# A change to a kernel

A Trainium2 kernel in raw Bass. Each change is traced through the code before it is run; then its result is given, and at the end why.

## The inputs

From the reference program:

~~~python
D_MODEL = 1024
BATCH = 1
SEQ = 256
DEPTH = 2
DEC_BATCH = 8
DEC_SEQ = 8
PAST_LEN = 1024
PAGE_SIZE = 128
N_A_LAYERS = DEPTH // 2
N_B_LAYERS = DEPTH - N_A_LAYERS
H_A = 8
DK_A = D_MODEL // (2 * H_A)
DV_A = D_MODEL // H_A
QK_W = H_A * DK_A
V_W = H_A * DV_A
IN_A_W = 2 * QK_W + 2 * V_W + 2 * H_A
CHUNK = 64
H_B = 8
HD_B = D_MODEL // H_B
QB_W = H_B * HD_B
BLOCK = 256
TOPK = 3
Q_BLOCK = 64
D_FF = 4 * D_MODEL
ALPHA = (2.0 * DEPTH) ** 0.25
BETA = (8.0 * DEPTH) ** -0.25
LN_EPS = 1e-5
F32 = jnp.float32
kernel_name = "yoco_mlstm_moba_decoder_step"
_drawn_inputs = setup_inputs
def setup_inputs(seed: int = 0) -> dict:
    key = jax.random.key(seed)
    ks = jax.random.split(key, 20)
    nrm = jax.random.normal
    n_pages = PAST_LEN // PAGE_SIZE
    n_used = DEC_BATCH * n_pages
    n_pool = (5 * n_used + 3) // 4
    page_table = jax.random.permutation(ks[0], n_pool)[:n_used].reshape(DEC_BATCH, n_pages).astype(jnp.int32)
    x_prompt = nrm(ks[1], (BATCH, SEQ, D_MODEL), F32)
    x_sample = nrm(ks[2], (DEC_BATCH, DEC_SEQ, D_MODEL), F32)
    state_C = 0.5 * nrm(ks[3], (N_A_LAYERS, DEC_BATCH, H_A, DK_A, DV_A), F32)
    state_n = nrm(ks[4], (N_A_LAYERS, DEC_BATCH, H_A, DK_A), F32)
    state_m = nrm(ks[5], (N_A_LAYERS, DEC_BATCH, H_A), F32)
    cache_k = nrm(ks[6], (n_pool, PAGE_SIZE, H_B, HD_B), F32)
    cache_v = nrm(ks[7], (n_pool, PAGE_SIZE, H_B, HD_B), F32)
    in_scale = jnp.concatenate([jnp.ones((2 * QK_W,), F32), jnp.full((V_W,), BETA, F32),
                                jnp.ones((V_W + 2 * H_A,), F32)]) * (D_MODEL ** -0.5)
    w_in_a = nrm(ks[8], (N_A_LAYERS, D_MODEL, IN_A_W), F32) * in_scale
    b_gate_a = jnp.concatenate([0.1 * nrm(ks[9], (N_A_LAYERS, H_A), F32),
                                3.0 + jax.random.uniform(ks[10], (N_A_LAYERS, H_A), F32, 0.0, 3.0)], axis=-1)
    w_out_a = nrm(ks[11], (N_A_LAYERS, V_W, D_MODEL), F32) * (V_W ** -0.5 * BETA)
    w_q_b = nrm(ks[12], (N_B_LAYERS, D_MODEL, QB_W), F32) * (D_MODEL ** -0.5)
    w_out_b = nrm(ks[13], (N_B_LAYERS, QB_W, D_MODEL), F32) * (QB_W ** -0.5 * BETA)
    kv_scale = jnp.concatenate([jnp.ones((QB_W,), F32), jnp.full((QB_W,), BETA, F32)]) * (D_MODEL ** -0.5)
    w_kv = nrm(ks[14], (D_MODEL, 2 * QB_W), F32) * kv_scale
    w_up = nrm(ks[15], (DEPTH, D_MODEL, D_FF), F32) * (D_MODEL ** -0.5)
    w_down = nrm(ks[16], (DEPTH, D_FF, D_MODEL), F32) * (D_FF ** -0.5 * BETA)
    ln_g = 1.0 + 0.02 * nrm(ks[17], (DEPTH, 2, D_MODEL), F32)
    ln_b = 0.02 * nrm(ks[18], (DEPTH, 2, D_MODEL), F32)
    return {"x_prompt": x_prompt, "x_sample": x_sample, "state_C": state_C, "state_n": state_n,
            "state_m": state_m, "cache_k": cache_k, "cache_v": cache_v, "page_table": page_table,
            "w_in_a": w_in_a, "b_gate_a": b_gate_a, "w_out_a": w_out_a, "w_q_b": w_q_b,
            "w_out_b": w_out_b, "w_kv": w_kv, "w_up": w_up, "w_down": w_down,
            "ln_g": ln_g, "ln_b": ln_b}
def setup_inputs(seed=0):
    import zlib
    import numpy as np
    out = dict(_drawn_inputs(seed))
    spreads = {}
    factors = {}
    for name, (base, spread) in spreads.items():
        noise = np.random.default_rng([zlib.crc32(name.encode()), seed]).standard_normal(out[name].shape)
        drawn = base * np.exp(spread * noise) if base else spread * noise
        out[name] = jnp.asarray(drawn.astype(out[name].dtype))
    for name, factor in factors.items():
        out[name] = (out[name] * factor).astype(out[name].dtype)
    return out
~~~

## The kernel

This version passes the check below. Parts that the changes do not touch are left out, as marked.

~~~python
import numpy as np
import concourse.bass as bass
from concourse import mybir
from contextlib import ExitStack
F32 = mybir.dt.float32
F32R = mybir.dt.float32r
I32 = mybir.dt.int32
ALU = mybir.AluOpType
ACT = mybir.ActivationFunctionType
AX = mybir.AxisListType
DM = 1024
NC8 = DM // 128
# ... lines 13 to 23 left out
EPS = 1e-5
QSCALE = 128.0 ** -0.5
Q_QK, Q_O, Q_V, Q_WOA, Q_MLP0, Q_WQ, Q_WK, Q_WV, Q_WOB, Q_MLP1, N_QUADS = 0, 1, 2, 3, 4, 12, 13, 14, 15, 16, 24
# ... lines 27 to 29 left out
NT = 8 * N_QUADS
TW = T + 2
RAW, SPL = 4, 4
K_FIRST = 2
# ... lines 34 to 38 left out
    ident = np.eye(128, dtype=np.float32)
# ... lines 40 to 75 left out
def bcast(ap, axis, n):
    v = ap.unsqueeze(axis)
    shape = list(v.shape)
    shape[axis] = n
    return v.to_broadcast(shape)
class Own:
    def __init__(self, eng, sem):
        self.eng, self.sem, self.n, self.shift = eng, sem, 0, 0
# ... lines 84 to 92 left out
    before = sum(1 for x in range(q) if (x in ACT_QUADS) == mine and x not in SUM_QUADS)
    return (0 if mine else 1), 8 * before + t % 8 + 1
def build(nc, x_prompt, x_sample, state_C, state_n, state_m, cache_k, cache_v, page_table,
# ... lines 96 to 99 left out
    with ctx:
        at = [nc.sbuf_base + (-nc.sbuf_base) % 64]
        top = nc.sbuf_usable_end
        def put(name, shape, dt=F32, where=at):
            size = 4 * int(np.prod(shape[1:]))
            t = nc.alloc_sbuf_tensor_at(name, shape, dt, offset=where[0])
            where[0] += size + (-size) % 32
            assert where[0] <= top, (name, where[0], top)
            return t
# ... lines 109 to 114 left out
        WL = [put(f"w_lo{i}", [128, 8, 128], F32R) for i in range(SPL)]
        X = put("x", [128, NC8, T])
        xh_at = at[0]
        XH = put("x_hi", [128, NC8, TW], F32R)
        XL = put("x_lo", [128, NC8, TW], F32R)
        qk_at = [at[0]]
        hh_at = at[0]
# ... lines 122 to 130 left out
        FR = [put(f"fm{i}", [128, T]) for i in range(2)]
        fs_at = at[0]
        FS = [put(f"sq{i}", [128, T]) for i in range(2)]
# ... lines 134 to 137 left out
        ident, ones, bmask = base[:, 0:128], base[:, 128:256], base[:, 256:264]
        bmask4 = base[:, 264:268]
        lnT = put("ln_cols", [128, 64])
# ... lines 141 to 152 left out
        phase = at[0]
# ... lines 154 to 156 left out
        E = [put(f"decay{i}", [128, 448], F32, a) for i in range(2)]
        W = [put(f"weight{i}", [128, 448], F32, a) for i in range(3)]
# ... lines 159 to 161 left out
        WGL = put("wg_lo", [128, 8, 128], F32R, ewk)
# ... lines 163 to 193 left out
        b_ = [phase]
        KT = [put(f"k_turned{i}", [128, H, 256], F32, b_) for i in range(2)]
        pt_at = [phase]
        PT = [put(f"probs_turned{i}", [128, 16, 128], F32, pt_at) for i in range(2)]
        raw_at = [raw2_at]
        page = [put(f"page{i}", [128, DM], F32, w_) for i, w_ in enumerate([b_] * 4 + [raw_at] * 4)]
        var = put("ln_var", [128, T], F32, lt_at)
        sd = put("ln_std", [128, T], F32, lt_at)
        ev = put("ln_eps_row", [128, T], F32, lt_at)
        tmp = put("ln_tmp", [128, T], F32, lt_at)
        h1_at = [phase]
        HH.append(put("h_hi1", [128, NC8, T], F32R, h1_at))
        HL.append(put("h_lo1", [128, NC8, T], F32R, h1_at))
        pr = [b_[0]]
        L = [put(f"logits{i}", [128, 2, PAGES * PG], F32, b_) for i in range(2)]
# ... lines 209 to 218 stand in the diff
        sm = put("soft_small", [128, 2, 56], F32, b_)
        rs = put("ln_rstd", [128, T], F32, b_)
        nmu = put("ln_neg_mu", [128, T], F32, b_)
# ... lines 222 to 228 stand in the diff
        def sem(name):
            return ctx.enter_context(nc.semaphore(name))
        s_raw = [sem(f"raw_loaded{i}") for i in range(RAW)]
        s_hi, s_lo, s_mm = sem("w_hi_split"), sem("w_lo_split"), sem("tile_done")
        s_ev = [sem("act_emptied"), sem("dve_emptied")]
        s_xr = sem("x_chunk_final")
# ... lines 235 to 240 left out
        s_xt, s_xh, s_xl, s_xf = sem("x_turned"), sem("x_hi_done"), sem("x_lo_done"), sem("x_copied")
# ... lines 242 to 252 left out
        s_nc = sem("n_col_in")
        s_sp, s_D, s_E, s_W = sem("mS_done"), sem("decay_log"), sem("decay_exp"), sem("weights_done")
# ... lines 255 to 267 stand in the diff
        s_to = [sem(f"turn_out{i}") for i in range(2)]
        s_pS, s_pmx, s_pex, s_pnm, s_pT, s_pTc, s_pV, s_pA = [
# ... lines 270 to 277 left out
        s_kA, s_kD, s_ptt, s_ptc, s_xhp, s_on, s_ot, s_ao = [
# ... lines 279 to 283 left out
        SCORE_BANK = (4, 7, 5, 6)
        OWN_BANK, TURN_BANK = (1, 0), ((2, 3, 0, 2), (2, 1, 3, 0))
# ... lines 286 to 323 left out
        def wsrc(u):
            q, j = u // 4, u % 4
            c = 256 * j
            for m, first in enumerate((Q_MLP0, Q_MLP1)):
# ... lines 328 to 330 left out
                        return lhs_k(w_up[m][:, 1024 * g + c:1024 * g + c + 256])
                    return lhs_k(w_down[m][1024 * g:1024 * g + 1024, c:c + 256])
# ... lines 333 to 344 stand in the diff
                if RPREV[u] >= 0:
                    sp.wait_ge(s_lo, 2 * RPREV[u] + 2)
                sp.dma_start(raw[RBUF[u]][:, :, :], wsrc(u)).then_inc(s_raw[RBUF[u]], 16)
            sp.dma_start(base[:, :], c_base).then_inc(s_base, 16)
            for i in range(4):
                c = slice(256 * i, 256 * i + 256)
                sp.dma_start(XS[:, 0:2, c], x_prompt[0][:, c].rearrange("(t p) c -> p t c", p=128)).then_inc(s_x[i], 16)
            load_unit(0)
            sp.dma_start(m0, state_m[0].rearrange("b h -> h b"), allow_slow_non_contiguous=True).then_inc(s_m0, 16)
            sp.dma_start(bg[0:8, :], b_gate_a[0:1, 0:8].rearrange("a h -> h a"), allow_slow_non_contiguous=True).then_inc(s_m0, 16)
            sp.dma_start(bg[32:40, :], b_gate_a[0:1, 8:16].rearrange("a h -> h a"), allow_slow_non_contiguous=True).then_inc(s_m0, 16)
            load_unit(1)
            sp.dma_start(cml[:, :], c_mlstm).then_inc(s_ml, 16)
            sp.dma_start(sel[:, :], c_sel).then_inc(s_ml, 16)
            load_unit(2)
            load_unit(3)
            sp.dma_start(lnN[0:32, :], ln_g.rearrange("l w (c p) -> (l w c) p", p=128)).then_inc(s_ln, 16)
            sp.dma_start(lnN[32:64, :], ln_b.rearrange("l w (c p) -> (l w c) p", p=128)).then_inc(s_ln, 16)
            sp.dma_start(n0[:, :], state_n[0].rearrange("b h k -> b (h k)")).then_inc(s_n0, 16)
            sp.dma_start(table[:, :], page_table.rearrange("b p -> (b p)").unsqueeze(0)).then_inc(s_tab, 16)
# ... lines 365 to 370 left out
            sp.wait_ge(s_mt, 1)
            sp.dma_start(row_scratch[:, :], R[2][:, :]).then_inc(s_mbw, 16)
            load_unit(7)
            sp.wait_ge(s_mbw, 16)
            for h in range(H):
                sp.dma_start(MB[h][:, :], row_scratch[h:h + 1, :].to_broadcast([128, T])).then_inc(s_mb, 16)
            for u in range(8, 4 * Q_WQ + 4):
                load_unit(u)
            sp.wait_ge(s_co, 16 * 8)
            sp.wait_ge(s_po, 16 * 4)
            sp.dma_start(cat[:, :], c_attn).then_inc(s_at, 16)
            sp.wait_ge(s_tab, 16)
            def load_page(g):
                cache, index = (cache_k, g) if g < NPG else (cache_v, g - NPG)
                number = sp.value_load(table[0:1, index:index + 1], min_val=0, max_val=cache_k.shape[0] - 1)
                if g >= RING:
                    sp.wait_ge(s_used, g - RING + 1)
# ... lines 388 to 394 left out
            sp.wait_ge(s_mm, 8 * Q_WQ)
            pages(0, 4)
            sp.wait_ge(s_lo, 8 * Q_WQ + 8)
            pages(4, 8)
            load_unit(4 * Q_WK + 2)
            load_unit(4 * Q_WK + 3)
            pages(8, 22)
            load_unit(4 * Q_WV)
            pages(22, 30)
            load_unit(4 * Q_WV + 1)
            pages(30, 40)
            load_unit(4 * Q_WV + 2)
            pages(40, NPG + 9)
            load_unit(4 * Q_WV + 3)
            pages(NPG + 9, NPG + 19)
            load_unit(4 * Q_WOB)
            pages(NPG + 19, NPG + 28)
# ... lines 412 to 425 stand in the diff
            def dense(t, hi, lo, chunk_ready=None, width=T, bank_free=None):
                before = 2 if t < 8 * Q_MLP0 + 2 else 4
# ... lines 428 to 433 left out
                for k in range(8):
# ... lines 435 to 438 left out
                    last = mm(out, WL[t % SPL][:, k, :], hi[:, k, 0:width], start=False, stop=(k == 7))
                last.then_inc(s_mm, 1)
# ... lines 441 to 446 left out
            def turn3(bank, src):
                nc.tensor.transpose(bank[:, 0:128], src[:, 0:128], ident)
                nc.tensor.transpose(bank[:, 128:256], src[:, 128:256], ident)
                return nc.tensor.transpose(bank[0:64, 256:384], src[:, 256:320], ident)
            def gates(k):
                if k == 0:
                    pe.wait_ge(s_gl, 1)
                pe.wait_ge(s_xl, k + 1)
                mm(ps[5][:, 0:T], WGH[:, k, :], XH[:, k, 0:T], start=(k == 0), stop=False)
                mm(ps[5][:, 0:T], WGH[:, k, :], XL[:, k, 0:T], start=False, stop=False)
                last = mm(ps[5][:, 0:T], WGL[:, k, :], XH[:, k, 0:T], start=False, stop=(k == 7))
                if k == 7:
                    last.then_inc(s_gp, 1)
# ... lines 460 to 463 left out
            for n in range(8):
# ... lines 465 to 473 left out
                bank = x_bank(n)
# ... lines 475 to 485 left out
            for k in range(8):
                last = mm(out, WL[0][:, k, :], XH[:, k, 0:T], start=False, stop=(k == 7))
# ... lines 488 to 494 left out
            for j in range(4):
                last = nc.tensor.transpose(ps[7][:, 352 + 8 * j:360 + 8 * j], n0[:, 128 * j:128 * j + 128],
# ... lines 497 to 508 left out
            for j in range(4):
                s = sel[:, j * 128:(j + 1) * 128]
                mm(ps[7][:, 64 + 64 * j:128 + 64 * j], s, atr[:, :], start=True, stop=True)
                last = mm(ps[7][:, 320 + 8 * j:328 + 8 * j], s, ael, start=True, stop=True)
# ... lines 513 to 547 left out
            def numerator(h):
                j, r, w, bank = h // 2, slice(64 * (h % 2), 64 * (h % 2) + 64), W[h % 3], ps[6 + h % 2]
# ... lines 550 to 582 left out
            def state_step(n):
# ... lines 584 to 589 left out
                if 2 <= n < 6:
# ... lines 591 to 594 left out
                    for half in range(2):
# ... lines 596 to 598 left out
                        for c in range(4):
                            h, k0 = 2 * j + c // 2, 128 * j + 32 * c
                            last = mm(c_bank(j, half)[32 * c:32 * c + 32, :], wsK[rows, 2, k0:k0 + 32],
                                      Vm[rows, h, :, :].rearrange("p b v -> p (b v)"), start=True, stop=True,
                                      skip_group_check=True)
                        last.then_inc(s_cp, 1)
# ... lines 605 to 627 left out
            def ln_stats(l):
                pe.wait_ge(s_st, 6 * l + 6)
                mm(ps[2][:, 0:T], ones, A1[:, :], start=True, stop=False)
                mm(ps[3][:, 0:T], ones, A2[:, :], start=True, stop=False)
                pe.wait_ge(s_xr, 8 * l + 8)
# ... lines 633 to 638 stand in the diff
                        t = 8 * (q0 + i) + n
                        if i == 0 and n == 0:
                            first_dense(t, l)
                        elif kind == "u":
                            dense(t, XH, XL, None, TW)
                        else:
                            if n == 0:
                                pe.wait_ge(s_hl, hl0 + 8 * g + 8)
# ... lines 647 to 652 stand in the diff
                dense(8 * Q_WQ + n, XH, XL, None, TW)
            def p_scores(h):
                if h >= 1:
# ... lines 656 to 658 left out
            def p_turn(h):
# ... lines 660 to 663 left out
                nc.tensor.transpose(ps[3][:, 0:128], pl[:, 0:128], ident)
                nc.tensor.transpose(ps[3][:, 128:256], pl[:, 128:256], ident)
                nc.tensor.transpose(ps[3][:, 256:384], pl[:, 256:384], ident).then_inc(s_pT, 1)
# ... lines 667 to 684 left out
            def turn_page(P):
                pe.wait_ge(s_in[P % RING], 16 * (P // RING + 1))
                for half in range(2):
                    k = 2 * (P % 2) + half
                    slot_free(P // 2, k)
                    bank = slot_bank(P // 2, k)
                    for j in range(4):
                        h = 4 * half + j
                        last = nc.tensor.transpose(bank[:, 128 * j:128 * j + 128],
                                                   page[P % RING][:, 128 * h:128 * h + 128], ident)
                    last.then_inc((s_half, s_used)[half], 1)
            def own_scores(p):
                slot_free(p, 4)
                for G in range(2):
                    for a_ in range(2):
                        for j in range(4):
                            h, c = 4 * a_ + j, 128 * G + 64 * a_
                            last = mm(slot_bank(p, 4)[32 * j:32 * j + 32, c:c + 64],
# ... lines 703 to 705 left out
            def k_extra(p):
                n, odd = divmod(p - K_FIRST, 2)
# ... lines 708 to 716 left out
            def score_pair(pair):
# ... lines 718 to 726 left out
                for a_ in range(2):
                    for j in range(4):
                        last = mm(ps[SCORE_BANK[2 * a_ + r // 2]][32 * j:32 * j + 32,
# ... lines 730 to 733 left out
            def probs_turn(G):
# ... lines 735 to 737 left out
                for a_ in range(2):
                    last = nc.tensor.transpose(ps[OWN_BANK[G]][0:64, 128 * a_:128 * a_ + 128], PO[:, G, a_, :], ident)
                last.then_inc(s_ptt, 1)
                for c in range(4):
# ... lines 742 to 745 left out
                    for i in range(4):
                        m = 4 * c + i
                        pe.wait_ge(s_ex, 10 * G + 2 + m // 2 + 1)
                        last = nc.tensor.transpose(ps[TURN_BANK[G][c]][:, 128 * i:128 * i + 128],
# ... lines 750 to 753 left out
            def own_values(G):
                pe.wait_ge(s_ptc, 5 * G + 1)
                pe.wait_ge(s_tv, 8)
                for bb in range(4):
                    for a_ in range(2):
                        for j in range(4):
                            h, c = 4 * a_ + j, 256 * (bb % 2) + 128 * a_
                            last = mm(o_bank(G, bb)[32 * j:32 * j + 32, c:c + 128],
# ... lines 762 to 764 left out
            def page_values(G, q):
# ... lines 766 to 770 left out
                for a_ in range(2):
                    for j in range(4):
                        h, c = 4 * a_ + j, 256 * (bb % 2) + 128 * a_
                        last = mm(o_bank(G, bb)[32 * j:32 * j + 32, c:c + 128],
# ... lines 775 to 780 left out
            def v_turn(n):
# ... lines 782 to 784 left out
                turn3(ps[2 + n % 2], FR[n % 2]).then_inc(s_tp, 1)
            def out_turn(G, half):
                pe.wait_ge(s_on, 2 * G + half + 1)
                for bb in (2 * half, 2 * half + 1):
                    for a_ in range(2):
                        c = 256 * (bb % 2) + 128 * a_
                        last = nc.tensor.transpose(o_bank(G, bb)[:, c:c + 128], ON[G][:, bb, a_, :], ident)
                last.then_inc(s_ot, 1)
# ... lines 793 to 822 left out
                    p_step(q // 3)
            out_turn(1, 1)
# ... lines 825 to 838 stand in the diff
            own = Own(act, s_a)
            split_upto = [0]
            def split(t):
# ... lines 842 to 846 left out
                A(WH[t % SPL][:, :, :], raw[RBUF[u]][:, :, 128 * (t % 2):128 * (t % 2) + 128], ACT.Copy)\
                    .then_inc(s_hi, 1)
                split_upto[0] = t + 1
            def split_to(t):
                while split_upto[0] <= min(t, NT - 1):
# ... lines 852 to 863 left out
            A(WGH[:, :, 32:40], wgraw[:, :, 8:16], ACT.Copy).then_inc(s_gh, 1)
            for n in range(8):
                act.wait_ge(s_xt, n + 1)
                A(XH[:, n, 0:T], x_bank(n)[:, 0:T], ACT.Copy).then_inc(s_xh, 1)
                if n < 2:
                    A(X[:, n, :], x_bank(n)[:, 0:T], ACT.Copy).then_inc(s_xfa, 1)
            split_to(3)
            def rows_log():
                act.wait_ge(s_gabs, 1)
                own(A(R[2][:, :], R[2][:, :], ACT.Exp, scale=-1.0))
                A(R[2][:, :], R[2][:, :], ACT.Ln, bias=1.0).then_inc(s_gln, 1)
            def rows_exp():
                act.wait_ge(s_mt, 1)
                A(R[1][:, :], R[1][:, :], ACT.Exp, scale=-1.0).then_inc(s_emn, 1)
# ... lines 878 to 914 left out
            def normalised(h):
# ... lines 916 to 918 left out
                r, bank, d = slice(64 * (h % 2), 64 * (h % 2) + 64), ps[6 + h % 2], rd[h % 2]
# ... lines 920 to 958 left out
            def squared(l, n):
                act.wait_ge(s_xr, 8 * l + n + 1)
                if n >= 2:
                    act.wait_ge(s_st, 6 * l + max(n - 2, 1))
                A(FS[n % 2][:, :], X[:, n, :], ACT.Square).then_inc(s_sqd, 1)
            def rstd(l):
                act.wait_ge(s_var, l + 1)
                own(A(rs[:, :], var[:, :], ACT.Ln))
                A(rs[:, :], rs[:, :], ACT.Exp, scale=-0.5).then_inc(s_rs, 1)
            def prompt_state_out():
                act.wait_ge(s_np, 1)
                A(npr[:, :], ps[5][0:1, :], ACT.Copy)
                A(Wst[:, :], ps[4][:, :], ACT.Copy).then_inc(s_nadd, 1)
# ... lines 972 to 976 left out
            def mlp(l, q0, hl0):
                for i, (kind, g) in enumerate(MLP_ORDER):
                    for n in range(8):
# ... lines 980 to 998 left out
                        else:
                            split_to(t + 4)
                            if i == 7 and l == 0:
# ... lines 1002 to 1009 stand in the diff
                if n == 0:
                    gain_bias(0)
                x_rounded(0, n)
                squared(0, n)
# ... lines 1014 to 1020 left out
            def kv_out(i):
                bank = slot_bank(K_FIRST + 2 * i + 1, 4)
# ... lines 1023 to 1025 left out
                A(KO[i % 2][:, 0:2, :], bank[:, 0:256].rearrange("p (t c) -> p t c", t=2), ACT.Copy)
                A(KO[i % 2][0:64, 2, :], bank[0:64, 256:384], ACT.Copy).then_inc(s_tc, 1)
# ... lines 1028 to 1032 left out
            def kvq(i):
# ... lines 1034 to 1038 left out
                A(to, UK[i % 2][:, :], ACT.Identity, bias=cb[:, t % 4:t % 4 + 1],
                  scale=QSCALE if i < 8 else 1.0).then_inc(s_ev[0], 1)
# ... lines 1041 to 1046 left out
            def p_exp(h):
                act.wait_ge(s_pmx, h + 1)
                pl, st = PL[h % 2], pst[:, 8 * h:8 * h + 8]
# ... lines 1050 to 1064 left out
            def q_lay(G):
# ... lines 1066 to 1068 left out
                for bb in range(4):
                    ins = A(QZ[G][:, :, bb, 8 * bb:8 * bb + 8],
# ... lines 1071 to 1078 left out
            def k_extra(p):
                n, odd = divmod(p - K_FIRST, 2)
# ... lines 1081 to 1107 left out
            def out_copy(G, half):
                act.wait_ge(s_ot, 2 * G + half + 1)
                for bb in (2 * half, 2 * half + 1):
                    b = 4 * G + bb
                    src = ps[4 + 2 * G + bb // 2][:, 256 * (bb % 2):256 * (bb % 2) + 256]\
                        .rearrange("p (h r) -> p h r", h=8)[:, :, 8 * bb:8 * bb + 8]
                    ins = A(AO[:, :, 8 * b:8 * b + 8], src, ACT.Copy)
                ins.then_inc(s_ao, 1)
# ... lines 1116 to 1142 left out
            for n in range(8):
                A(HH[0][:, n, 0:TP], AT[:, n, :], ACT.Copy).then_inc(s_xhp, 1)
# ... lines 1145 to 1147 left out
            for n in range(8):
                A(HH[0][:, n, TP:T], AO[:, n, :], ACT.Copy).then_inc(s_xh, 1)
            for n in range(8):
                t = 8 * Q_WOB + n
                split_to(t + 4)
                if n == 0:
                    gain_bias(2)
# ... lines 1155 to 1173 stand in the diff
            V = nc.vector
            own = Own(dve, s_d)
            split_upto = [0]
# ... lines 1177 to 1181 left out
            def split_to(t):
                while split_upto[0] <= min(t, NT - 1):
# ... lines 1184 to 1186 left out
            def x_rest(n):
# ... lines 1188 to 1190 left out
                V.tensor_tensor(XL[:, n, 0:T], x_bank(n)[:, 0:T], XH[:, n, 0:T].bitcast(F32), ALU.subtract)\
                    .then_inc(s_xl, 1)
            def x_copy(n):
                V.tensor_copy(X[:, n, :], x_bank(n)[:, 0:T]).then_inc(s_xf, 1)
# ... lines 1195 to 1212 left out
            V.scalar_tensor_tensor(R[2][:, :], R[1][:, :], -1.0, R[1][:, :], ALU.mult, ALU.max).then_inc(s_gabs, 1)
# ... lines 1214 to 1316 left out
            def residual(l, t, scale):
                n = t % 8
                dve.wait_ge(s_mm, t + 1)
                if scale is None:
                    ins = V.tensor_tensor(X[:, n, :], X[:, n, :], dense_bank(t)[:, 0:T], ALU.add)
                else:
                    ins = V.scalar_tensor_tensor(X[:, n, :], X[:, n, :], scale, dense_bank(t)[:, 0:T],
# ... lines 1324 to 1333 left out
            def state(n):
# ... lines 1335 to 1345 left out
                if n >= 3:
                    j = n - 3
                    for half in range(2):
                        dve.wait_ge(s_cp, 2 * j + half + 1)
                        for bb in range(4):
                            b = 4 * half + bb
                            ins = V.scalar_tensor_tensor(C0[:, j, b, 0:128], C0[:, j, b, 0:128], aeP[:, j, b:b + 1],
                                                         c_bank(j, half)[:, 128 * bb:128 * bb + 128], ALU.mult, ALU.add)
                        ins.then_inc(s_cadd, 1)
# ... lines 1355 to 1366 left out
            def stats(l):
                dve.wait_ge(s_lnp, 2 * l + 1)
                own(V.tensor_scalar(nmu[:, :], ps[2][:, 0:T], -1.0 / DM, None, ALU.mult))
                own(V.tensor_tensor(tmp[:, :], nmu[:, :], nmu[:, :], ALU.mult))
                if l % 2:
                    own(V.scalar_tensor_tensor(ev[:, :], var[:, :], EPS, var[:, :], ALU.mult, ALU.mult))
                dve.wait_ge(s_lnp, 2 * l + 2)
                own(V.scalar_tensor_tensor(var[:, :], ps[3][:, 0:T], 1.0 / DM, tmp[:, :], ALU.mult, ALU.subtract))
                if l % 2:
                    V.scalar_tensor_tensor(var[:, :], var[:, :], 0.0, ev[:, :], ALU.max, ALU.add).then_inc(s_var, 1)
                else:
                    V.tensor_scalar(var[:, :], var[:, :], 0.0, EPS, ALU.max, ALU.add).then_inc(s_var, 1)
            def rebuilt(l, n):
                c = 8 * l + n
                own(V.tensor_tensor(X[:, n, :], X[:, n, :], nmu[:, :], ALU.add))
                own(V.scalar_tensor_tensor(X[:, n, :], X[:, n, :], lnA[:, c:c + 1], (rs if l == 1 else sd)[:, :],
                                           ALU.mult, ALU.mult))
                if l == 1:
                    own(V.tensor_scalar(X[:, n, :], X[:, n, :], lnA[:, 32 + c:33 + c], None, ALU.add))
                else:
                    own(V.scalar_tensor_tensor(X[:, n, :], var[:, :], lnA[:, 32 + c:33 + c], X[:, n, :],
                                               ALU.mult, ALU.add))
            def refined(l):
                dve.wait_ge(s_rs, l + 1)
# ... lines 1391 to 1396 stand in the diff
                        t = 8 * (q0 + i) + n
                        f, sq, bank = FR[n % 2], FS[n % 2], dense_bank(t)
                        if kind == "u":
                            if i == 0 and n == 0:
                                split_to(t + 4)
                                stats(l)
                                refined(l)
                                own(V.tensor_tensor(sd[:, :], var[:, :], rs[:, :], ALU.mult))
                            dve.wait_ge(s_mm, t + 1)
                            own(V.scalar_tensor_tensor(f[:, :], nmu[:, :], bank[:, T:T + 1], bank[:, 0:T],
                                                       ALU.mult, ALU.add))
                            V.scalar_tensor_tensor(f[:, :], sd[:, :], bank[:, T + 1:TW], f[:, :], ALU.mult, ALU.add)\
# ... lines 1409 to 1413 left out
                            if l == 0 and i == 1 and n == 0:
                                dve.wait_ge(s_np, 1)
                                own(V.tensor_tensor(nout[:, :].rearrange("p (h k) -> p h k", h=8),
                                                    n0[:, :].rearrange("p (h k) -> p h k", h=8),
                                                    bcast(cols[0:8, 48:56], 2, DK), ALU.mult))
                                V.tensor_tensor(nout[:, :], nout[:, :], ps[5][32:40, :], ALU.add).then_inc(s_nout, 1)
# ... lines 1420 to 1425 stand in the diff
                            if i == 7 and l == 0:
                                if n == 0:
                                    gain_bias(1)
                                if n < 7:
# ... lines 1430 to 1435 stand in the diff
                u, bank = UK[i % 2], dense_bank(t)
                dve.wait_ge(s_mm, t + 1)
                if i >= 2:
                    dve.wait_ge(s_ev[0], evac(t - 2)[1])
                V.tensor_scalar(cb[:, t % 4:t % 4 + 1], bank[:, T + 1:TW], QSCALE if i < 8 else 1.0, None, ALU.mult)
                own(V.scalar_tensor_tensor(u[:, :], nmu[:, :], bank[:, T:T + 1], bank[:, 0:T], ALU.mult, ALU.add))
                V.tensor_tensor(u[:, :], u[:, :], rs[:, :], ALU.mult).then_inc(s_uk, 1)
            for i in range(8):
                t = 8 * Q_WQ + i
                if i == 0:
                    split_to(t + 4)
                    stats(1)
                    refined(1)
# ... lines 1449 to 1451 left out
            def p_max(h):
# ... lines 1453 to 1455 left out
                pl, st = PL[h % 2], pst[:, 8 * h:8 * h + 8]
                own(V.scalar_tensor_tensor(pl[:, :], dist, SLOPES[h], ps[2][:, 0:384], ALU.mult, ALU.add))
                V.tensor_reduce(st[:, 0:1], pl[:, 0:128], AX.X, ALU.max, negate=True)
                V.tensor_reduce(st[:, 1:2], pl[:, 128:384], AX.X, ALU.max, negate=True).then_inc(s_pmx, 1)
            def p_norm(h):
                dve.wait_ge(s_pex, h + 1)
                pl, st = PL[h % 2], pst[:, 8 * h:8 * h + 8]
                own(V.reciprocal(st[:, 4:6], st[:, 2:4]))
                V.tensor_scalar(pl[:, 0:128], pl[:, 0:128], st[:, 4:5], None, ALU.mult).then_inc(s_pnm, 1)
                V.tensor_scalar(pl[:, 128:384], pl[:, 128:384], st[:, 5:6], None, ALU.mult).then_inc(s_pnm, 1)
# ... lines 1466 to 1482 left out
            def k_extra(p):
                n, odd = divmod(p - K_FIRST, 2)
# ... lines 1485 to 1492 left out
            def logits(G, c):
                bsum = parts(G)[0]
                bank = ps[SCORE_BANK[c]]
# ... lines 1496 to 1529 left out
            def scale_out(G, half):
                rden = sm[:, G, 54:56]
                for c in (2 * half, 2 * half + 1):
# ... lines 1533 to 1536 left out
                    ins = V.tensor_scalar(ON[G][:, bb:bb + 2, a_, :],
# ... lines 1538 to 1597 left out
            for n in range(8):
                dve.wait_ge(s_xh, 8 * 3 + n + 1)
                V.tensor_tensor(HL[0][:, n, TP:T], AO[:, n, :], HH[0][:, n, TP:T].bitcast(F32), ALU.subtract)\
                    .then_inc(s_xl, 1)
            for n in range(8):
                t = 8 * Q_WOB + n
                residual(2, t, None)
                if n == 0:
                    gain_bias(2)
# ... lines 1607 to 1627 stand in the diff
            own = Own(pool, s_p)
            def sums(l, n):
                pool.wait_ge(s_sqd, 8 * l + n + 1)
                first = n == 1
                if not first:
                    pool.wait_ge(s_st, 6 * l + n - 1)
                G.tensor_tensor(A1[:, :], X[:, 0, :] if first else A1[:, :], X[:, n, :], ALU.add)
                G.tensor_tensor(A2[:, :], FS[0][:, :] if first else A2[:, :], FS[n % 2][:, :], ALU.add)\
                    .then_inc(s_st, 1)
# ... lines 1637 to 1641 left out
            for b in range(NB):
                ins = G.tensor_copy(aqZ[:, :, b, 8 * (b % 4):8 * (b % 4) + 8], aqT[:, :, 8 * b:8 * b + 8])
            ins.then_inc(s_aqz, 1)
            pool.wait_ge(s_hg, H)
            pool.wait_ge(s_vc, 8)
            for h in range(H):
                G.tensor_tensor(Vm[:, h, :, :], bcast(VT[0:64, 2, h, 0:128], 1, 4),
                                bcast(bmask4[0:64, :], 2, 128), ALU.mult).then_inc(s_vm, 1)
            for n in range(1, 7):
                sums(0, n)
# ... lines 1652 to 1657 left out
            for group in range(2):
                G.memset(QZ[group][:, :, :, :], 0.0).then_inc(s_qzz, 1)
            for n in range(1, 7):
# ... lines 1661 to 1672 stand in the diff
        (1, NB, H, DK, 128), (1, NB, H, DK), (1, NB, H), (NB, LS, H, 128), (NB, LS, H, 128)]
def kernel(**inputs):
    import concourse.bacc as bacc
# ... lines 1676 to 1688 left out
~~~

## The check

Each version is built for the chip and then run in the instruction-level simulator with its race detector on. The run must end, and the outputs must be finite and agree with the reference within bounds. A version can fail by a data race, a semaphore race, a deadlock, NaN or inf, wrong values, a read of memory that it has not written, or a refusal by the build. The simulator fills memory that was never written with NaN and refuses most reads of bytes that still belong to an earlier tile.

## Change 1, to the kernel above

~~~diff
--- before.py
+++ after.py
@@ -209,10 +209,15 @@
         PL = [put(f"p_logit{i}", [128, 384], F32, pr) for i in range(2)]
         PTt = [put(f"p_turned{i}", [128, 384], F32, pr) for i in range(2)]
         pst = put("p_stats", [128, 8 * 8], F32, pr)
-        on_at, ko_at, yo_at = [b_[0] - 8192], [b_[0] - 8192], [phase]
+        on_at, ko_at = [b_[0] - 8192], [b_[0] - 8192]
         ON = [put(f"o_rows{i}", [128, 4, 2, 128], F32, on_at) for i in range(2)]
-        YO = [put(f"y_out{i}", [128, 3, 256], F32, yo_at) for i in range(4)]
         KO = [put(f"turned{i}", [128, 3, 128], F32, ko_at) for i in range(2)]
+        gb_at, fin_at = [on_at[0] - 8192], [b_[0]]
+        gbR = put("gain_bias_rows", [128, 2, DM], F32, gb_at)
+        st = put("y_stats", [128, 3, 8, 6], F32, fin_at)
+        mv = put("y_mean_var", [128, 3, 2], F32, fin_at)
+        fin = put("y_small", [128, 4, 3], F32, fin_at)
+        evc, vc, rsc, nmr = [fin[:, i, :] for i in range(4)]
         QZ = [put("q_padded0", [128, H, 4, 32], F32, b_)]
         PTo = [put("own_turned0", [64, 2, 128], F32, b_)]
         PO = put("own_probs", [128, 2, 2, 64], F32, b_)
@@ -222,7 +227,10 @@
         QZ.append(put("q_padded1", [128, H, 4, 32], F32, b_))
         PTo.append(put("own_turned1", [64, 2, 128], F32, b_))
         UK = [put(f"kvq{i}", [128, T], F32, b_) for i in range(2)]
-        at_at = [xh_at]
+        at_at, yt_at = [xh_at], [xh_at]
+        Yt = put("y_tok", [128, 3, DM], F32, yt_at)
+        YZ = [put(f"y_rest{i}", [128, DM], F32, yt_at) for i in range(2)]
+        assert yt_at[0] <= hh_at
         AT = put("attn_prompt", [128, H, TP], F32, at_at)
         AO = put("attn_sample", [128, H, TS], F32, at_at)
         ps = [ctx.enter_context(nc.psum_tensor(f"ps{i}", [128, 512], F32)) for i in range(8)]
@@ -255,13 +263,14 @@
         s_num, s_hg, s_hh, s_hl = [sem(n) for n in ("num_done", "gated", "h_hi_done", "h_lo_done")]
         s_kt, s_wk, s_cp, s_cadd, s_np, s_nadd = [
             sem(n) for n in ("k_tokens", "wsk_done", "c_product", "c_added", "n_product", "n_added")]
-        s_yt, s_yA, s_yD, s_ys, s_yp = [
-            sem(n) for n in ("y_turned", "y_copied_act", "y_copied_dve", "y_sample_out", "y_prompt_out")]
+        s_yt, s_ty, s_yf, s_ys, s_yp = [
+            sem(n) for n in ("y_turned", "y_turn_read", "y_finished", "y_sample_out", "y_prompt_out")]
+        s_evr, s_evt, s_gbr = sem("eps_row_done"), sem("eps_turned"), sem("gain_bias_rows_in")
         s_vm, s_aqz, s_cq, s_cqc = [
             sem(n) for n in ("v_masked_done", "aq_padded_done", "cq_cast", "cq_copied")]
-        s_sqd, s_pc = sem("chunk_squared"), sem("pool_centred")
-        s_st, s_lnp, s_var, s_rs, s_t, s_F, s_xn = [
-            sem(n) for n in ("sums_done", "stats_cast", "var_done", "rstd_guess", "centred", "ln_out", "x_gained")]
+        s_sqd = sem("chunk_squared")
+        s_st, s_lnp, s_var, s_rs, s_xn = [
+            sem(n) for n in ("sums_done", "stats_cast", "var_done", "rstd_guess", "x_gained")]
         s_gbh, s_gb, s_lnf, s_uk, s_nout, s_lna = [
             sem(n) for n in ("gain_bias_hi", "gain_bias_cols", "ln_factors", "kvq_scaled", "n_summed", "ln_alpha")]
         s_tp, s_tc, s_tv = sem("turn_done"), sem("turn_copied"), sem("v_turn_copied")
@@ -333,12 +342,6 @@
             w, c0 = {Q_QK: (win, 0), Q_V: (win, 1024), Q_O: (win, 2048), Q_WOA: (w_out_a[0], 0),
                      Q_WK: (w_kv, 0), Q_WV: (w_kv, 1024), Q_WQ: (w_q_b[0], 0), Q_WOB: (w_out_b[0], 0)}[q]
             return lhs_k(w[:, c0 + c:c0 + c + 256])
-        def y_copy(m, odd, eng, copy, done):
-            n = 2 * m + odd
-            eng.wait_ge(s_yt, n + 1)
-            c = slice(128 * odd, 128 * odd + 128)
-            copy(YO[m][:, 0:2, c], ps[4 + n % 4][:, 0:256].rearrange("p (t c) -> p t c", t=2))
-            copy(YO[m][0:64, 2, c], ps[4 + n % 4][0:64, 256:384]).then_inc(done, 1)
         @block.sync
         def _(sp):
             def load_unit(u):
@@ -412,14 +415,18 @@
             load_unit(4 * Q_WOB + 1)
             pages(NPG + 28, 2 * NPG)
             sp.wait_ge(s_used, 2 * NPG)
-            for u in range(4 * Q_WOB + 2, NT // 2):
+            for u in range(4 * Q_WOB + 2, 4 * Q_MLP1 + 16):
                 load_unit(u)
-            for m in range(4):
-                sp.wait_ge(s_yA, m + 1)
-                sp.wait_ge(s_yD, m + 1)
-                sp.dma_start(y_prompt[0, :, 256 * m:256 * m + 256].rearrange("(t p) d -> p t d", p=128),
-                             YO[m][:, 0:2, :]).then_inc(s_yp, 16)
-            sp.wait_ge(s_yp, 16 * 4)
+            sp.wait_ge(s_xl, 32)
+            sp.wait_ge(s_ot, 4)
+            for i, row in ((0, ln_g), (1, ln_b)):
+                sp.dma_start(gbR[:, i, :], row[1, 1:2, :].to_broadcast([128, DM])).then_inc(s_gbr, 16)
+            for u in range(4 * Q_MLP1 + 16, NT // 2):
+                load_unit(u)
+            for i in range(2):
+                sp.wait_ge(s_yf, i + 1)
+                sp.dma_start(y_prompt[0, 128 * i:128 * i + 128, :], Yt[:, i, :]).then_inc(s_yp, 16)
+            sp.wait_ge(s_yp, 16 * 2)
         @block.tensor
         def _(pe):
             mm = nc.tensor.matmul
@@ -633,6 +640,19 @@
                 mm(ps[2][:, 0:T], ones, X[:, 7, :], start=False, stop=True).then_inc(s_lnp, 1)
                 pe.wait_ge(s_sqd, 8 * l + 8)
                 mm(ps[3][:, 0:T], ones, FS[1][:, :], start=False, stop=True).then_inc(s_lnp, 1)
+            def eps_turned():
+                pe.wait_ge(s_evr, 1)
+                for i, w in ((0, 128), (1, 128), (2, 64)):
+                    last = nc.tensor.transpose(ps[2][0:w, 8 * i:8 * i + 8], ev[0:8, 128 * i:128 * i + w],
+                                               ident[0:8, 0:8])
+                last.then_inc(s_evt, 1)
+            def y_turn(n):
+                pe.wait_ge(s_xr, 8 * 3 + n + 1)
+                if n == 0:
+                    pe.wait_ge(s_evr, 2)
+                if n >= 4:
+                    pe.wait_ge(s_ty, n - 3)
+                turn3(ps[2 + n % 4], X[:, n, :]).then_inc(s_yt, 1)
             def mlp(l, q0, hl0):
                 for i, (kind, g) in enumerate(MLP_ORDER):
                     for n in range(8):
@@ -647,6 +667,10 @@
                             dense(t, HH[g % 2], HL[g % 2])
                         if l == 0 and i == 0 and n == 1:
                             prompt_state()
+                        if l == 2 and i == 6 and n == 0:
+                            eps_turned()
+                        if l == 2 and i == 7 and n >= 1:
+                            y_turn(n - 1)
             mlp(0, Q_MLP0, 8)
             first_dense(8 * Q_WQ, 1)
             for n in range(1, 8):
@@ -825,14 +849,7 @@
             for n in range(8):
                 dense(8 * Q_WOB + n, HH[0], HL[0], (lambda k: (s_xl, 24 + k + 1)) if n == 0 else None)
             mlp(2, Q_MLP1, 40)
-            ln_stats(3)
-            for n in range(8):
-                pe.wait_ge(s_t, n // 2 + 1)
-                if n % 2:
-                    pe.wait_ge(s_F, n // 2 + 1)
-                if n >= 4:
-                    pe.wait_ge((s_yA, s_yD)[n % 2], n // 2 - 1)
-                turn3(ps[4 + n % 4], X[:, n, :]).then_inc(s_yt, 1)
+            y_turn(7)
         @block.scalar
         def _(act):
             A = nc.scalar.activation
@@ -1002,8 +1019,8 @@
                                 if n == 0:
                                     gain_bias(1)
                                 x_rounded(1, n)
-                            if i == 7:
-                                squared(l + 1, n)
+                            if i == 7 and l == 0:
+                                squared(1, n)
             for n in range(8):
                 t = 8 * Q_WOA + n
                 split_to(t + 4)
@@ -1155,19 +1172,12 @@
                 x_rounded(2, n)
                 squared(2, n)
             mlp(2, Q_MLP1, 40)
-            rstd(3)
-            for m in range(4):
-                n = 2 * m + 1
-                act.wait_ge(s_t, m + 1)
-                A(X[:, n, :], X[:, n, :], ACT.Identity, bias=lnT[:, 32 + 24 + n:33 + 24 + n],
-                  scale=lnT[:, 24 + n:25 + n]).then_inc(s_F, 1)
-            for m in range(4):
-                y_copy(m, 0, act, lambda dst, src: A(dst, src, ACT.Copy), s_yA)
-                act.wait_ge(s_yA, m + 1)
-                act.wait_ge(s_yD, m + 1)
-                act.dma_start(y_sample.rearrange("b t c -> (b t) c")[:, 256 * m:256 * m + 256],
-                              YO[m][0:64, 2, :]).then_inc(s_ys, 16)
-            act.wait_ge(s_ys, 16 * 4)
+            act.wait_ge(s_var, 4)
+            own(A(rsc, vc, ACT.Ln))
+            A(rsc, rsc, ACT.Exp, scale=-0.5).then_inc(s_rs, 1)
+            act.wait_ge(s_yf, 3)
+            act.dma_start(y_sample.rearrange("b t c -> (b t) c"), Yt[0:64, 2, :]).then_inc(s_ys, 16)
+            act.wait_ge(s_ys, 16)
             act.wait_ge(s_out, 16 * outs[0])
         @block.vector
         def _(dve):
@@ -1391,6 +1401,19 @@
                 own(V.scalar_tensor_tensor(tmp[:, :], rs[:, :], -0.5, var[:, :], ALU.mult, ALU.mult))
                 own(V.tensor_tensor(tmp[:, :], tmp[:, :], rs[:, :], ALU.mult))
                 own(V.scalar_tensor_tensor(rs[:, :], tmp[:, :], 1.5, rs[:, :], ALU.add, ALU.mult))
+            def y_stats(n):
+                dve.wait_ge(s_yt, n + 1)
+                for i, w in ((0, 128), (1, 128), (2, 64)):
+                    ins = V.bn_stats(st[0:w, i, n, :], ps[2 + n % 4][0:w, 128 * i:128 * i + 128])
+                if n == 7:
+                    own(ins)
+            def y_gained(n):
+                bank, c = ps[2 + n % 4], slice(128 * n, 128 * n + 128)
+                if n == 0:
+                    dve.wait_ge(s_gbr, 32)
+                V.tensor_tensor(Yt[:, 0:2, c], bank[:, 0:256].rearrange("p (t c) -> p t c", t=2),
+                                bcast(gbR[:, 0, c], 1, 2), ALU.mult)
+                V.tensor_tensor(Yt[0:64, 2, c], bank[0:64, 256:384], gbR[0:64, 0, c], ALU.mult).then_inc(s_ty, 1)
             def mlp(l, q0, c0):
                 for i, (kind, g) in enumerate(MLP_ORDER):
                     for n in range(8):
@@ -1420,6 +1443,15 @@
                         else:
                             if i == 2:
                                 rebuilt(l, n)
+                            if l == 2 and i == 4 and n == 0:
+                                V.memset(mv[:, :, :], 0.0)
+                                V.memset(evc, 1.0)
+                                V.scalar_tensor_tensor(ev[:, :], var[:, :], EPS, var[:, :], ALU.mult, ALU.mult)\
+                                    .then_inc(s_evr, 1)
+                            if l == 2 and i == 6 and n == 4:
+                                dve.wait_ge(s_evt, 1)
+                                V.tensor_copy(evc[:, 0:2], ps[2][:, 0:16:8])
+                                V.tensor_copy(evc[0:64, 2:3], ps[2][0:64, 16:17]).then_inc(s_evr, 1)
                             dve.wait_ge(s_mm, t + 1)
                             V.tensor_tensor(X[:, n, :], X[:, n, :], bank[:, 0:T], ALU.add)\
                                 .then_inc(s_xr if i == 7 else s_ev[1], 1)
@@ -1430,6 +1462,9 @@
                                     split_to(t + 4)
                                 x_low(1, n)
                             split_to(t + 4)
+                            if i == 7 and l == 2 and n >= 1:
+                                y_stats(n - 1)
+                                y_gained(n - 1)
             mlp(0, Q_MLP0, 8)
             def kvq(i):
                 t = 8 * Q_WQ + i
@@ -1607,21 +1642,24 @@
                 split_to(t + 3)
                 x_low(2, n)
             mlp(2, Q_MLP1, 40)
-            stats(3)
-            for m in range(2):
-                pair = X[:, 2 * m:2 * m + 2, :]
-                own(V.tensor_tensor(pair, pair, bcast(nmu[:, :], 1, 2), ALU.add))
-            refined(3)
-            for m in range(4):
-                pair = X[:, 2 * m:2 * m + 2, :]
-                if m >= 2:
-                    dve.wait_ge(s_pc, m - 1)
-                own(V.tensor_tensor(pair, pair, bcast(rs[:, :], 1, 2), ALU.mult))
-                n = 2 * m
-                V.tensor_scalar(X[:, n, :], X[:, n, :], lnT[:, 24 + n:25 + n], lnT[:, 56 + n:57 + n],
-                                ALU.mult, ALU.add).then_inc(s_t, 1)
-            for m in range(4):
-                y_copy(m, 1, dve, V.tensor_copy, s_yD)
+            y_stats(7)
+            for i, w in ((0, 128), (1, 128), (2, 64)):
+                ins = V.bn_aggr(mv[0:w, i, :], st[0:w, i, :, :].rearrange("p n s -> p (n s)"))
+            own(ins)
+            V.scalar_tensor_tensor(vc, mv[:, :, 1], 0.0, evc, ALU.max, ALU.add).then_inc(s_var, 1)
+            y_gained(7)
+            dve.wait_ge(s_rs, 4)
+            own(V.scalar_tensor_tensor(nmr, rsc, -0.5, vc, ALU.mult, ALU.mult))
+            own(V.tensor_tensor(nmr, nmr, rsc, ALU.mult))
+            own(V.scalar_tensor_tensor(rsc, nmr, 1.5, rsc, ALU.add, ALU.mult))
+            own(V.scalar_tensor_tensor(nmr, mv[:, :, 0], -1.0, rsc, ALU.mult, ALU.mult))
+            for i, w in ((0, 128), (1, 128), (2, 64)):
+                if i == 2:
+                    dve.wait_ge(s_yf, 1)
+                own(V.scalar_tensor_tensor(YZ[i % 2][0:w, :], gbR[0:w, 0, :], nmr[0:w, i:i + 1], gbR[0:w, 1, :],
+                                           ALU.mult, ALU.add))
+                V.scalar_tensor_tensor(Yt[0:w, i, :], Yt[0:w, i, :], rsc[0:w, i:i + 1], YZ[i % 2][0:w, :],
+                                       ALU.mult, ALU.add).then_inc(s_yf, 1)
         @block.gpsimd
         def _(pool):
             G = nc.gpsimd
@@ -1661,12 +1699,6 @@
                 sums(1, n)
             for n in range(1, 7):
                 sums(2, n)
-            for n in range(1, 7):
-                sums(3, n)
-            pool.wait_ge(s_var, 4)
-            for m in range(2, 4):
-                pair = X[:, 2 * m:2 * m + 2, :]
-                G.tensor_tensor(pair, pair, bcast(nmu[:, :], 1, 2), ALU.add).then_inc(s_pc, 1)
 INS = ["x_prompt", "x_sample", "state_C", "state_n", "state_m", "cache_k", "cache_v", "page_table", "w_in_a",
        "b_gate_a", "w_out_a", "w_q_b", "w_out_b", "w_kv", "w_up", "w_down", "ln_g", "ln_b"]
 OUTS = [(1, TP, DM), (NB, LS, DM), (1, 1, H, DK, 128), (1, 1, H, DK), (1, 1, H), (1, TP, H, 128), (1, TP, H, 128),
~~~

### Trace

1. Hunks in order.
 - Allocation: YO removed. Added are gbR [128,2,1024] at on_at-8192, st [128,3,8,6], mv and fin at b_[0], and Yt [128,3,1024] plus two YZ at xh_at.
 - Semaphores: s_ty, s_yf, s_evr, s_evt, s_gbr; s_yA, s_yD, s_t, s_F, s_pc dropped.
 - SP: gain and bias rows loaded mid-stream; outputs stored from Yt.
 - PE: eps_turned into ps[2]; y_turn into ps[2..5] inside the last MLP group; ln_stats(3) removed.
 - ACT: squared(3) removed; rstd now on rsc.
 - DVE: y_stats, y_gained, the eps row, the final tail.
 - Pool: sums(3) and the centring removed.

2. Sizes. on_at is a list that put advances, and gb_at is formed after ON was placed. ON is 2 × 4096 bytes, so on_at[0] is back at b_[0], and gb_at = b_[0]-8192. gbR takes 8192 bytes and ends exactly at b_[0]. It covers ON and also KO (KO 2 × 1536, from the same base). fin_at starts at b_[0], under QZ0 (4096 bytes): st 576, mv 24 padded to 32, fin 48 padded to 64. All of it lies inside QZ[0]. `b_` itself is not advanced, so nothing else moves.

3. Is gbR's memory idle at load? SP waits s_xl 32 and s_ot 4. s_ot 4 means out_turn(1,1) has completed, so ON has been read. KO stores go out earlier; KO was already sharing memory with ON, so ON's writers had to wait for them. The old region is [b_-8192, b_), the tail of L, PT or KT areas. pr = b_[0] was taken before L, so [b_-8192,b_) lies after KT's 16384 bytes from phase plus four pages of 4096: b_ = phase+32768, and the last two of those pages (page2, page3) are the overlap. Pages' use is over at s_used 2·NPG, awaited just before. HH[1]/HL[1] sit at phase: each 8·320·4 = 10240 bytes, so 20480 in total, ending at phase+20480. gbR starts at phase+24576. They do not meet. PT occupies 16 × 128 × 4 × 2 = 16384 from phase, below gbR.

4. fin region versus late users. PL, PTt at pr = b_ after pages, and L at the same place: prompt and logits uses end before attention ends. QZ[0] is read by score matmuls; those precede W_OB matmuls on PE. st is first written in the last group at i==7; mv and evc at i==4 on DVE after s_mm waits for MLP1 tiles. A wait on s_mm for an MLP1 tile orders QZ reads, since PE finishes matmuls in program order. But does PL or L extend over QZ in a way that matters? L starts at pr, the same value as fin_at only if fin_at is taken before L: `fin_at = [b_[0]]` is evaluated after L has advanced b_. Correction: on_at and gb_at then are L's tail, not the pages' tail. L is 2 × 2 × (PAGES·PG) × 4 bytes.

5. Redo step 3 with that. L is two tensors of 2·PAGES·PG floats. With PAGES·PG = 1024, each is 8192 bytes, so b_ = phase+49152, and on_at = phase+40960, exactly L[1]. gb_at evaluates to on_at after ON's puts, minus 8192: L[1] again. L[1]'s readers are the softmax and probs turns of G=1, before ON[1] is written, before s_ot 4. ON[0] is then in L[1]'s place too, an overlap of the passing version. HH1/HL1 end at phase+20480, below. If lines left out differ in PAGES, gbR still equals ON's bytes, and s_ot 4 covers their last reader. The DMA thus overwrites only idle bytes; s_xl 32 is produced by the HL[0] writes, after out copies.

6. Yt at xh_at. XH is 8·322·4 = 10304 bytes, XL the same: 20608. Yt 12288 + YZ 2 × 4096 = 20480. The assertion `yt_at[0] <= hh_at` holds if hh_at = xh_at+20608 or after more; hh_at is at[0] right after XL. Is XH/XL idle? y_gained(0) is written by DVE at i==7, n==1, after `s_mm >= t+1` for t = i 7, n 1. The "u" groups read XH and XL on PE. MLP_ORDER has eight entries; its kinds are four u and four d. The `x_rounded` at i==7 for l==0 means i==7 is d. PE completes in order, so every u tile before i==7 has finished. AT/AO, at the same base, were read by the W_OB preparation. Closed by s_mm.

7. Is XH written by others at that time? x_rounded(2,·) runs before mlp(2), on ACT and Pool; the i==7 branch is now limited to l==0. Closed.

8. PSUM ps[2..5] for y_turn. y_turn(n-1) follows dense of i=7, n. Which banks does dense_bank(t) use? The definition is left out. ln_stats(l) uses ps[2], ps[3] at the start of later layers with first_dense in progress; ps[2], ps[3] are the statistics' own banks, so dense may use ps[0], ps[1], ps[6], ps[7] for t after attention ("before = 2 if t < 8 * Q_MLP0 + 2 else 4", so four dense banks). Old y turns used ps[4..7] after all dense. Prompt state in l=0, i=0 uses ps[4], ps[5] during dense, and residual of prompt_state_out reads ps[4], ps[5] while dense runs; nout reads ps[5] at i==1. So ps[4], ps[5] are outside dense's four, and dense's four are drawn from 0,1,6,7. This supports no conflict.

9. ps[2] in eps_turned. PE waits s_evr 1, produced on DVE at i==4, n==0 after rebuilt. Earlier users of ps[2] are ln_stats(2), read by DVE stats(2) before. Transposes write columns 0..23. Input `ev[0:8, 128i:...]`, identity ident[0:8,0:8], output [w,8]: legal. DVE reads at i==6, n==4 after s_evt. `evc[:, 0:2]` from columns 0,8: row 0 of ev at each token. Third from 16. Good.

10. Deadlock check. PE eps_turned is issued after dense i=6, n=0, and needs DVE at i=4, n=0: DVE gets there with s_mm of earlier tiles. DVE at i=6, n=4 waits s_evt, which PE issues after tile n=0 of i=6. PE's dense tiles meanwhile may wait for evacuations up to four back; at i=6, n=4 the DVE needs only evt. No cycle.

11. y_turn(n-1) waits s_xr 8·3+n. Count: s_xr before: old code waited 8l+8 for l=3, and ln_stats(l) uses 8l+8, so residual at i==7 of mlp(2) produces 25..32. y_turn(0) waits 25, set by DVE residual of tile (7,0). PE has issued dense (7,0) and (7,1) first. DVE at n=1: after residual(7,1), y_stats(0) waits s_yt 1. PE produces that after dense(7,1). Good. y_turn(4) waits s_ty 1, from y_gained(0). At n=0 y_gained waits s_gbr 32, from SP.

12. SP loads: units up to 4·Q_MLP1+16 = 80, then the waits s_xl 32 and s_ot 4, then rows. Units to 80 with raw ring 4: unit 79 needs s_lo of an earlier unit, i.e. splits of tiles in MLP1's first half. These need no gbR. s_xl 32 is 8 each of x_low 0, 1, HL[0] pairs: used 24+k+1 for W_OB, so 32 is reached at W_OB. By unit 79 it is passed. gbr arrives before the last weights. No cycle.

13. Accuracy of eps. stats(2): l even, so the var written is max(var,0)+EPS; sd = var·rs. mlp: ev = var·EPS·var, as stats(l odd) computed for the prior scheme: `ev = var*EPS*var` with var still the preceding layer's. For l=1, var from l=0; so the eps row for l=3 uses var of l=2. Same. Is X in mlp(2) scaled equally? rebuilt(2) is unchanged: X·lnA·sd + var·b, which is var times true LN. True variance eps scales by var². Matches. lnA carries alpha; y is invariant.

14. ev and var have lt_at placement; ev written at i==4 with n==0, after rebuilt runs in i==2. Does rebuilt still use var later? No write of var follows stats(2). The same-engine read needs no wait as var was fenced earlier. ev's old contents were read at l=1. However lt_at's region: ev holds live until PE transposes. gain_bias uses elsewhere are unprinted.

15. bn_stats: input [w,128] from PSUM, output 6. bn_aggr on [w, 48] to [mean,var]. mv third rows 64..127 are memset 0, evc 1.0, so Ln sees 1 there. `fin` rsc and nmr are fully written before reading. evc's memset then tensor_copy on the same engine: WAW; the memset is seen by s_evr increments afterwards. mv's memset lies before the same increment, and bn_aggr comes after DVE's wait on s_evt. Only `if n == 7: own(ins)` fences st; in-order completion on DVE makes the last wait cover prior writes, though y_gained and earlier bn_stats lie before.

16. evc is read in the vc op: last producer was tensor_copy incrementing s_evr to 2 with no DVE wait on it; later own fences on DVE exceed it in queue order, so covered. Yt first read by the final op: y_gained(7) last inc s_ty, then own chains follow. y_gained(7) comes after own, but four own ops come after it, and strict FIFO completion covers it. YZ[0] reuse at i=2 writes after op i=0's read, with s_yf 1 awaited.

17. s_rs 4: previously each rstd increments once, l = 0,1,2 → 3, now 4. s_var 4: stats(0..2) plus this. s_sqd, s_st reach lower totals with no waiter: squared(3) and sums(3) are gone together, ln_stats(3) too. y_turn's bank ps[2] at n=0 waits s_evr 2; ps[2] for n=4 waits s_ty 1. s_ty fires on the second gain op, after bn_stats reads. s_lnp unaffected.

18. Engine operand legality: gbR[0:w,0,:] etc. SBUF, start partition 0. `bcast(gbR[:,0,c],1,2)` gives [128,2,128] zero step. bank one PSUM input. mv[:,:,1] stride 2. row[1,1:2,:].to_broadcast matches ln_g[1,1], the fourth LN, index 24..31. Yt writes finish, s_yf 1, 2, 3 in order; SP waits i+1, ACT waits 3.

19. Weighing: no printed line shows a fault. Riskiest is the in-loop turns into ps[2..5] beside dense; `pe.wait_ge(s_ty, n - 3)` orders turn reuse, and dense's bank list is unseen but ps[2..5] are otherwise used alongside dense. The forecast is a pass, with doubt left to the unprinted banks.

Verdict before the run: it passes the check (chance of passing: 75 in 100).

### Result

The version passed the check. It also gave the right result on a Trainium2 chip.

## Why change 1 passed

A near version failed with a data race:

~~~text
RaceCondition: Single-core race (core 0)
READ(y_stats_160) without proper synchronization with prior op WRITE(y_stats_160) which is DVE instruction #1094, but this READ is only synchronized with DVE instructions through #1093.
Prior Instruction I-13652 : DVE BNStats wait:S[y_turned]>=7 out=[dt.float32@y_stats_160_set+36:[[144, 128], [1, 6]]] in=[dt.float32@ps4_set:[[512, 128], [1, 128]]] 
Current Instruction I-13661 : DVE BNStatsAggregate out=[dt.float32@y_mean_var_161_set:[[6, 128], [1, 2]]] in=[dt.float32@y_stats_160_set:[[144, 128], [1, 48]]] 
~~~

From that version to this one:

~~~diff
--- before.py
+++ after.py
@@ -230,5 +230,5 @@
         at_at, yt_at = [xh_at], [xh_at]
         Yt = put("y_tok", [128, 3, DM], F32, yt_at)
-        YZ = put("y_rest", [128, DM], F32, yt_at)
+        YZ = [put(f"y_rest{i}", [128, DM], F32, yt_at) for i in range(2)]
         assert yt_at[0] <= hh_at
         AT = put("attn_prompt", [128, H, TP], F32, at_at)
@@ -1405,5 +1405,7 @@
                 dve.wait_ge(s_yt, n + 1)
                 for i, w in ((0, 128), (1, 128), (2, 64)):
-                    V.bn_stats(st[0:w, i, n, :], ps[2 + n % 4][0:w, 128 * i:128 * i + 128])
+                    ins = V.bn_stats(st[0:w, i, n, :], ps[2 + n % 4][0:w, 128 * i:128 * i + 128])
+                if n == 7:
+                    own(ins)
             def y_gained(n):
                 bank, c = ps[2 + n % 4], slice(128 * n, 128 * n + 128)
@@ -1643,5 +1645,6 @@
             y_stats(7)
             for i, w in ((0, 128), (1, 128), (2, 64)):
-                V.bn_aggr(mv[0:w, i, :], st[0:w, i, :, :].rearrange("p n s -> p (n s)"))
+                ins = V.bn_aggr(mv[0:w, i, :], st[0:w, i, :, :].rearrange("p n s -> p (n s)"))
+            own(ins)
             V.scalar_tensor_tensor(vc, mv[:, :, 1], 0.0, evc, ALU.max, ALU.add).then_inc(s_var, 1)
             y_gained(7)
@@ -1652,7 +1655,9 @@
             own(V.scalar_tensor_tensor(nmr, mv[:, :, 0], -1.0, rsc, ALU.mult, ALU.mult))
             for i, w in ((0, 128), (1, 128), (2, 64)):
-                own(V.scalar_tensor_tensor(YZ[0:w, :], gbR[0:w, 0, :], nmr[0:w, i:i + 1], gbR[0:w, 1, :],
+                if i == 2:
+                    dve.wait_ge(s_yf, 1)
+                own(V.scalar_tensor_tensor(YZ[i % 2][0:w, :], gbR[0:w, 0, :], nmr[0:w, i:i + 1], gbR[0:w, 1, :],
                                            ALU.mult, ALU.add))
-                V.scalar_tensor_tensor(Yt[0:w, i, :], Yt[0:w, i, :], rsc[0:w, i:i + 1], YZ[0:w, :],
+                V.scalar_tensor_tensor(Yt[0:w, i, :], Yt[0:w, i, :], rsc[0:w, i:i + 1], YZ[i % 2][0:w, :],
                                        ALU.mult, ALU.add).then_inc(s_yf, 1)
         @block.gpsimd
~~~

The easiest break is one DVE instruction reading what earlier DVE instructions wrote: the three `bn_aggr` read what 24 `bn_stats` wrote into `st` (eight chunks, three token groups). The Vector page says the pipeline flush does not make a same-engine read-after-write safe, and that a semaphore does.

The near version lacked `if n == 7: own(ins)`. Its message names I-13652, a BNStats at element offset 36 (i = 0, n = 6: 0·48 + 6·6), and I-13661, BNStatsAggregate. The reader was ordered only through DVE instruction #1093; the write was #1094. In this version the last `bn_stats` of `y_stats(7)` passes through `own`, whose body is left out; by its use it makes DVE wait for its own instruction. DVE is a strict FIFO, so that wait on the last of the 24 also covers the earlier ones.

The second `own(ins)`, after `bn_aggr`, does the same for `mv` before `vc` is formed. That pair is likely at risk too, but the message does not name it.

The banks are handled separately: `y_gained` raises `s_ty` on its last read, and `pe.wait_ge(s_ty, n - 3)` holds the turn four chunks later. Whether the near version's stale read would show on a chip: not run.

The trace in hindsight. Step 15 decided it: "Only `if n == 7: own(ins)` fences st". Step 19 instead ranked the PSUM turns riskiest.

Step 3 is false: "the last two of those pages (page2, page3) are the overlap". `on_at` is formed after `L` advanced `b_`, so the overlap is `L`'s tail; step 4 corrects this.

Step 12 is false: s_xl 32 is "8 each of x_low 0, 1, HL[0] pairs". Those make 24; `x_rest` adds the other 8.

Step 7 is false in two places. It puts the rounding "on ACT and Pool", but the printed code calls `x_rounded` on ACT and `x_low` on DVE, and Pool calls neither. The branch "now limited to l==0" is that of `squared`; `x_rounded` already stood under `if i == 7 and l == 0`.

Step 17's "s_lnp unaffected" is false: without `ln_stats(3)` its total falls from 8 to 6, which is harmless because `stats(3)`, the waiter on 7 and 8, is gone too.

Step 8 rested on dense banks that are left out, and step 5 took PAGES·PG = 1024 without its definition. The pass supports both closings in the simulator. The right result on the chip is settled by its own run.

To carry over. When a change adds a Vector reduction that gathers many earlier Vector writes, check that a wait that covers the last writer, or an explicit drain, stands between them, since queue order alone does not make the read safe.
